# A change to a kernel

A Trainium2 kernel in Tile. Each change is traced through the code before it is run; then its result is given, and at the end why.

## The inputs

From the reference program:

~~~python
D_MODEL = 1024
BATCH = 1
SEQ = 1024
DEPTH = 1
GRID_W = 64
D_MIX = D_MODEL
D_CONV = D_MIX // 2
D_ATTN = D_MIX - D_CONV
HEAD_DIM = 64
N_HEADS = D_ATTN // HEAD_DIM
CONV_WIDTH = 31
NA_ROWS = 8
NA_COLS = 16
D_FF = -(-8 * D_MODEL // (3 * 256)) * 256
D_IN = 2 * D_CONV + 3 * D_ATTN
EPS = 1e-6
kernel_name = "hybrid_conformer_conv_neighbourhood_attn_block"
_drawn_inputs = setup_inputs
def setup_inputs(seed: int = 0) -> dict:
    key = jax.random.key(seed)
    ks = jax.random.split(key, 16)
    f32 = jnp.float32
    n = lambda k, shape, s: (jax.random.normal(k, shape, f32) * s).astype(f32)
    return {
        "x": n(ks[0], (BATCH, SEQ, D_MODEL), 1.0),
        "norm1_g": 1.0 + n(ks[1], (DEPTH, D_MODEL), 0.02),
        "w_in": n(ks[2], (DEPTH, D_MODEL, D_IN), D_MODEL ** -0.5),
        "q_norm_g": 1.0 + n(ks[3], (DEPTH, HEAD_DIM), 0.02),
        "k_norm_g": 1.0 + n(ks[4], (DEPTH, HEAD_DIM), 0.02),
        "rpb": n(ks[5], (DEPTH, N_HEADS, 2 * NA_ROWS - 1, 2 * NA_COLS - 1), 0.1),
        "dw_kernel": n(ks[6], (DEPTH, CONV_WIDTH, D_CONV), CONV_WIDTH ** -0.5),
        "dw_bias": n(ks[7], (DEPTH, D_CONV), 0.02),
        "conv_ln_g": 1.0 + n(ks[8], (DEPTH, D_CONV), 0.02),
        "conv_ln_b": n(ks[9], (DEPTH, D_CONV), 0.02),
        "w_out": n(ks[10], (DEPTH, D_MIX, D_MODEL), D_MIX ** -0.5),
        "norm2_g": 1.0 + n(ks[11], (DEPTH, D_MODEL), 0.02),
        "w_gate": n(ks[12], (DEPTH, D_MODEL, D_FF), D_MODEL ** -0.5),
        "w_up": n(ks[13], (DEPTH, D_MODEL, D_FF), D_MODEL ** -0.5),
        "w_down": n(ks[14], (DEPTH, D_FF, D_MODEL), D_FF ** -0.5),
    }
def setup_inputs(seed=0):
    import zlib
    import numpy as np
    out = dict(_drawn_inputs(seed))
    spreads = {}
    factors = {'norm1_g': 5.151,
     'q_norm_g': 8.0,
     'k_norm_g': 8.0,
     'rpb': 5.783,
     'dw_bias': 11.391,
     'conv_ln_g': 19.796,
     'conv_ln_b': 19.197,
     'norm2_g': 4.093}
    for name, (base, spread) in spreads.items():
        noise = np.random.default_rng([zlib.crc32(name.encode()), seed]).standard_normal(out[name].shape)
        drawn = base * np.exp(spread * noise) if base else spread * noise
        out[name] = __import__('jax').numpy.asarray(drawn.astype(out[name].dtype))
    for name, factor in factors.items():
        out[name] = (out[name] * factor).astype(out[name].dtype)
    return out
~~~

## The kernel

This version passes the check below. Parts that the changes do not touch are left out, as marked.

~~~python
import numpy as np
import concourse.bass as bass
import concourse.tile as tile
from concourse import bacc, bass_utils, mybir
F32 = mybir.dt.float32
F32R = mybir.dt.float32r
I32 = mybir.dt.int32
AF = mybir.ActivationFunctionType
OP = mybir.AluOpType
PSUM = bass.MemoryType.PSUM
P = 128
D = 1024
S = 1024
KB = D // P
DC = 512
NH = 8
HD = 64
CW = 31
FF = 2816
FB = FF // P
EPS = 1e-6
NEG = -1e30
GW = 64
AR = 12
SIDE = ((16, 17, 18, 19, 20, 21, 22),) * 2 + ((16, 17, 18, 19, 20, 21, 22, 23, 24),) + (tuple(range(16, 28)),)
WIN = ((0, 24, 8), (8, 32, 0), (24, 32, 0), (40, 24, 0))
def layout(v):
    f = {k: np.asarray(a)[0] for k, a in v.items()}
    w_in = f["w_in"]
    ag = w_in[:, :2 * DC].reshape(KB, P, 8, P).transpose(2, 1, 0, 3)
    qkv = w_in[:, 2 * DC:].reshape(4, 2, P, 3, 512).transpose(3, 0, 2, 1, 4)
    gu = np.stack([f["w_gate"], f["w_up"]]).reshape(2, KB, P, FB, P).transpose(3, 0, 2, 1, 4)
    order = [m + h * FB // 2 for m in range(FB // 2) for h in range(2)]
    gs = gu[order[:4]].reshape(4, 2, P, 2, 512)
    wq = f["w_out"].reshape(2, 2, 2, P, 2, 512)[::-1].transpose(0, 4, 1, 3, 2, 5)
    pairs = [(k, d) for k in range(2) for d in range(2)]
    w4, g4 = [np.stack(w) for w in ([wq[k, d] for k, d in pairs], [gs[:, d, :, k] for k, d in pairs])]
    wd = f["w_down"].reshape(FB, P, D)
    par = np.concatenate([
        f["norm1_g"].reshape(KB, P).T,
        f["dw_kernel"].reshape(CW, 4, P).transpose(2, 1, 0).reshape(P, 4 * CW),
        f["dw_bias"].reshape(4, P).T,
        f["conv_ln_g"].reshape(4, P).T,
        f["conv_ln_b"].reshape(4, P).T,
        np.concatenate([f["q_norm_g"]] * 2)[:, None],
        np.concatenate([f["k_norm_g"]] * 2)[:, None],
    ], axis=1)
    out = {
        "x": f["x"],
        "xt": f["x"].T.reshape(4, 2, P, 2, 512).transpose(3, 0, 2, 1, 4),
        "ag": ag.reshape(8, P, KB * P),
        "qkv": qkv.reshape(3, 4, P, 1024),
        "w4": w4.reshape(4, P, 2048),
        "g4": g4.reshape(4, P, 2048),
        "gu": gu.reshape(FB, 2, P, KB * P),
        "wd": wd,
        "g2": f["norm2_g"][None],
        "rpb": f["rpb"],
        "par": par,
    }
    return {k: np.ascontiguousarray(a) for k, a in out.items()}
def body(tc, a):
    from contextlib import ExitStack
    with ExitStack() as ctx:
        build(ctx, tc, a)
def build(ctx, tc, a):
    nc = tc.nc
    pe, act, dve, pool = nc.tensor, nc.scalar, nc.vector, nc.gpsimd
    sb = ctx.enter_context(tc.tile_pool(name="sb", bufs=1))
    ps = ctx.enter_context(tc.tile_pool(name="ps", bufs=1, space=PSUM))
    ctx.enter_context(tc.manual_schedule())
    dr = ctx.enter_context(tc.tile_pool(name="dr", bufs=1, space=bass.MemoryType.DRAM))
    def T(tag, shape, bufs, name, dt=F32):
        return sb.tile(shape, dt, tag=tag, bufs=bufs, name=name)
    def G(name, dt=F32):
        return T("G", [P, 1024], 22, name, dt)
    def R(name):
        return T("R", [P, 1024], 3, name)
    def H(name, dt=F32):
        return T("H", [P, 4096], 6, name, dt)
    def ST(name, dt=F32):
        return T("st", [P, 512], 5, name, dt)
    def SM(name, n=8):
        return T("sm", [P, 8], 16, name)[:, :n]
    def lr(w):
        return w[:, :512], w[:, 512:]
    def mm(name):
        return ps.tile([P, 512], F32, tag="mm", bufs=4, name=name)
    def tp(name):
        return ps.tile([P, 512], F32, tag="tp", bufs=2, name=name)
    def cv(name):
        return ps.tile([P, 1024], F32, tag="cv", bufs=1, name=name)
    def split(hi, lo, src, sub=(pool,)):
        act.copy(hi, src)
        n = src.shape[-1] // len(sub)
        for i, eng in enumerate(sub):
            sl = slice(i * n, (i + 1) * n)
            eng.tensor_tensor(*[w[..., sl] for w in (lo, src, hi.bitcast(F32))], OP.subtract)
    def mac(acc, l, r, start, stop):
        (lh, ll), (rh, rl) = l, r
        pe.matmul(acc, lh, rh, start=start, stop=False, skip_group_check=True)
        pe.matmul(acc, lh, rl, start=False, stop=False, skip_group_check=True)
        pe.matmul(acc, ll, rh, start=False, stop=stop, skip_group_check=True)
    woven = []
    def weave():
        if woven:
            woven.pop(0)()
    def unravel():
        while woven:
            weave()
    chunks, raws = [], {}
    pos = [0, 0]
    pending = []
    def want(src, name, dst, sub=(pool,), more=None):
        chunks.append((src, name, dst, sub, more))
    def add():
        if pending:
            pool.dma_start(*pending.pop(0), accum_op=OP.add)
    def issue():
        if pos[0] < len(chunks):
            src, name, _, _, more = chunks[pos[0]]
            raws[pos[0]] = R(name + "r")
            d = raws[pos[0]]
            if len(src.shape) == 3:
                d = d.rearrange("p (k m) -> p k m", k=src.shape[1])
            nc.sync.dma_start(d, src)
            if more is not None:
                pending.append((d, more))
            pos[0] += 1
    def take(n=1, ahead=True):
        for _ in range(n):
            i = pos[1]
            while pos[0] <= i:
                issue()
            _, _, dst, sub, _ = chunks[i]
            hi, lo = dst()
            split(hi, lo, raws.pop(i), sub)
            pos[1] += 1
            if ahead and pos[0] < i + 4:
                issue()
    def take_parts(jobs, n=4, sub=pool):
        i = pos[1]
        hi, lo = chunks[i][2]()
        w = 1024 // n
        def part(o):
            sl = slice(o, o + w)
            split(hi[:, sl], lo[:, sl], raws[i][:, sl], (sub,))
            if o + w == 1024:
                raws.pop(i)
                issue()
        pos[1] += 1
        jobs.extend(lambda o=o: part(o) for o in range(0, 1024, w))
    def g_pair(name, into):
        def dst():
            hl = (G(name + "h", F32R), G(name + "l", F32R))
            into.append(hl)
            return hl
        return dst
# ... lines 159 to 168 left out
    BLK = {"B11": 0, "B12": 1, "B21": 2, "B22": 3}
    SUM = {"P3": ("B12", "B22"), "P4": ("P2", "B21")}
    pw = {(w, n): dr.tile([P, 2048], F32, name=w + n) for w in ("w4", "g4") for n in ("P1", "P2")}
    wq = {}
    def block(w, n):
        return pw[w, n] if n in ("P1", "P2") else a[w][BLK[n]]
    def sum_step(w, n, m):
        if m in ("B12", "P1"):
            nc.scalar.dma_start(pw[w, n], block(w, m))
        else:
            pool.dma_start(pw[w, n], block(w, m), accum_op=OP.add, max_dma_last_dim=2048)
    at_step = {n + k: (w, *args) for k, w in enumerate(("w4", "g4"))
               for n, args in ((5, ("P1", "B12")), (8, ("P1", "B11")), (24, ("P2", "P1")), (32, ("P2", "B22")))}
    def wq_dst(n, j):
        def dst():
            if j == 0:
                wq[n] = H(f"w{n}", F32R)
            return [wq[n][:, o + j * 1024:o + j * 1024 + 1024] for o in (0, 2048)]
        return dst
    for n in ("B11", "P3", "P4", "P2", "P1", "B21", "B22"):
        for j in range(2):
            src, *more = [block("w4", m)[64 * j:64 * j + 64].rearrange("r (h e) -> (r h) e", h=2) for m in SUM.get(n, (n,))]
            want(src, f"{n}{j}", wq_dst(n, j), more=more[0] if more else None)
    hT = [[H(f"hT{h}{w}", F32R).rearrange("p (k s) -> p k s", s=512) for w in range(2)] for h in range(2)]
    x_t, xr = {}, {}
    FIRST, SECOND, ALL = slice(0, 256), slice(256, 512), slice(0, 512)
    def load_x(t):
        x_t[t] = G(f"x{t}")
        nc.sync.dma_start(x_t[t], a["x"][t * P:(t + 1) * P, :])
    def load_xt(h, kp, sl):
        if (h, kp) not in xr:
            xr[h, kp] = G(f"xt{h}{kp}").rearrange("p (k s) -> p k s", s=512)
        nc.sync.dma_start(xr[h, kp][:, :, sl], a["xt"][h, kp][:, :, sl])
    for kp in range(4):
        load_xt(0, kp, FIRST)
        if kp < 3:
            issue()
    ones = ST("ones")[:, :P]
    ident = T("ident", [P, P], 1, "ident")
    par = T("par", [P, 146], 1, "par")
    nc.scalar.dma_start(par, a["par"])
    g1 = par[:, 0:8]
    dwk = par[:, 8:132].rearrange("p (c t) -> p c t", t=CW)
    dwb, lng, lnb = par[:, 132:136], par[:, 136:140], par[:, 140:144]
    qg, kg = par[:, 144:145], par[:, 145:146]
    eps = T("eps", [P, 1], 1, "eps")
    dve.memset(eps, EPS)
    warm = SM("warm", 1)
    act.activation(warm, eps, AF.Sqrt)
    pool.memset(ones, 1.0)
    pool.affine_select(ident, ones, pattern=[[-1, P]], compare_op=OP.is_equal, fill=0.0,
                       base=0, channel_multiplier=1)
    qgs = T("qgs", [P, 1], 1, "qgs")
    dve.tensor_scalar(qgs, qg, HD ** -0.5, None, op0=OP.mult)
    t1 = [dr.tile([NH, 16, 15, ncol], F32, name=f"t1{ty}") for ty, ncol in enumerate((24, 32, 24))]
    tf = {(rh, ty): dr.tile([8, 16, NH, AR * t1[ty].shape[-1]], F32, name=f"tf{rh}{ty}")
          for rh in range(2) for ty in range(3)}
    def rstd_of(ss, scale, name):
        n = ss.shape[-1]
        sd = SM(name + "d", n)
        act.activation(sd, ss, AF.Sqrt, bias=eps, scale=scale)
        r = SM(name + "r", n)
        dve.reciprocal(r, sd)
        return r
    r1 = T("r1", [P, 8], 1, "r1")
    def h_split(h, k, sl):
        src = xr[h, k // 2][:, k % 2, sl]
        hi, lo = [w[:, k, sl] for w in hT[h]]
        act.activation(hi, src, AF.Copy, scale=g1[:, k:k + 1])
        dve.scalar_tensor_tensor(lo, src, g1[:, k:k + 1], hi.bitcast(F32), OP.mult, OP.subtract)
    def bn_sum(t, ss=None):
        st, mv = T("bn", [P, 2, 6], 2, f"sb{t}"), SM(f"sv{t}", 2)
        ss = SM(f"s1{t}", 1) if ss is None else ss
        for i in range(2):
            dve.bn_stats(st[:, i], x_t[t][:, i * 512:(i + 1) * 512])
        dve.bn_aggr(mv, st)
        dve.scalar_tensor_tensor(ss, mv[:, 0:1], mv[:, 0:1], mv[:, 1:2], OP.mult, OP.add)
        return ss, 1.0
    def sq_sum(t):
        ss = SM(f"s1{t}", 1)
        act.activation(cv(f"j{t}"), x_t[t], AF.Square, accum_out=ss)
        return ss, 1.0 / D
    def stats1(t):
        ss, scale = (bn_sum if t % 2 else sq_sum)(t)
        sd = SM(f"sd1{t}", 1)
        act.activation(sd, ss, AF.Sqrt, bias=eps, scale=scale)
        dve.reciprocal(r1[:, t:t + 1], sd)
    rb = []
    def r_rows(h):
        if not rb:
            rb.append(G("rb"))
        pt = tp(f"rb{h}")
        for i in range(4):
            pe.transpose(pt[:, i * P:(i + 1) * P], r1[:, 4 * h + i:4 * h + i + 1].to_broadcast([P, P]), ident)
        dve.tensor_copy(rb[0][:, h * 512:(h + 1) * 512], pt)
    def nat(n, t):
        z = mm(f"z{n}{t}")
        h, o = divmod(t * P, 512)
        for k in range(KB):
            mac(z, [q[:, k, o:o + P] for q in hT[h]],
                [q[:, (k % 2) * 512:(k % 2) * 512 + 512] for q in wn[n][k // 2]], k == 0, k == KB - 1)
            weave()
        return z
    u = []
    def span(t):
        lo, hi = max(0, 15 - t), min(S, S + 15 - t)
        return slice(lo, hi), slice(lo + t - 15, hi + t - 15)
    def conv_taps():
        for c in range(4):
            while len(u) <= c or not u[c][1]:
                yield False
            uc = u[c][0]
            acc = cv(f"cv{c}")
            dve.tensor_scalar(acc, uc, dwk[:, c, 15:16], dwb[:, c:c + 1], op0=OP.mult, op1=OP.add)
            yield True
            for t in range(CW):
                if t != 15 and t not in SIDE[c]:
                    o, i = span(t)
                    dve.scalar_tensor_tensor(acc[:, o], uc[:, i], dwk[:, c, t:t + 1], acc[:, o], OP.mult, OP.add)
                    yield True
            for _ in range(2 * len(SIDE[c])):
                if len(aside) <= c or not aside[c][1]:
                    side()
            dve.tensor_tensor(uc, acc, aside[c][0], OP.add)
            yield True
    aside = []
    def side_taps():
        for c in range(4):
            while len(u) <= c or not u[c][1]:
                yield
            uc = u[c][0]
            pa = G(f"pa{c}")
            aside.append([pa, False])
            for n, t in enumerate(SIDE[c]):
                o, i = span(t)
                if n == 0:
                    pool.memset(pa[:, S - 1:], 0.0)
                    act.activation(pa[:, o], uc[:, i], AF.Copy, scale=dwk[:, c, t:t + 1])
                else:
                    pr = G(f"pr{c}{t}")
                    act.activation(pr[:, o], uc[:, i], AF.Copy, scale=dwk[:, c, t:t + 1])
                    pool.tensor_tensor(pa[:, o], pa[:, o], pr[:, o], OP.add)
                aside[c][1] = n == len(SIDE[c]) - 1
                yield
    sides = side_taps()
    def side():
        next(sides, None)
    conv = conv_taps()
    def pump(n):
        for _ in range(n):
            if not next(conv, False):
                return
    qT, kT = H("qT").rearrange("p (c s) -> p c s", s=S), H("kT").rearrange("p (c s) -> p c s", s=S)
    def head_sq(n, t, z):
        sq, ss = ST(f"sq{n}{t}"), SM(f"s{n}{t}")
        r = r1[:, t:t + 1]
        if n == 0 or t < 4:
            act.activation(sq, z, AF.Square, scale=r)
            if n == 0:
                pump(1)
            dve.tensor_reduce(ss, sq.rearrange("p (h d) -> p h d", d=HD), mybir.AxisListType.X, OP.add)
        else:
            for h in range(NH):
                act.activation(sq[:, h * HD:(h + 1) * HD], z[:, h * HD:(h + 1) * HD], AF.Square, scale=r,
                               accum_out=ss[:, h:h + 1])
        sd = SM(f"d{n}{t}")
        act.activation(sd, ss, AF.Sqrt, bias=eps, scale=1.0 / HD)
        return sd
    def head_scale(n, t, z, sd):
        r = SM(f"r{n}{t}")
        dve.reciprocal(r, sd)
        dve.tensor_scalar(r, r, r1[:, t:t + 1], None, op0=OP.mult)
        zn = ST(f"zn{n}{t}")
        dve.tensor_tensor(zn.rearrange("p (h d) -> p h d", d=HD), z.rearrange("p (h d) -> p h d", d=HD),
                          r[:, :, None].to_broadcast([P, NH, HD]), OP.mult)
        return zn
    def head_T(n, t, zn):
        pt = tp(f"zt{n}{t}")
        for c in range(4):
            pe.transpose(pt[:, c * P:(c + 1) * P], zn[:, c * P:(c + 1) * P], ident)
        if n == 0:
            q5 = qT.rearrange("p c (h b i j) -> p c h b i j", h=2, b=4, j=16)
            p5 = pt.rearrange("p (c i b j) -> p c i b j", c=4, i=2, j=16)
            for i in range(2):
                act.activation(q5[:, :, t // 4, :, 2 * (t % 4) + i, :], p5[:, :, i], AF.Copy, scale=qgs)
        else:
            act.activation(kT[:, :, t * P:(t + 1) * P], pt.rearrange("p (c s) -> p c s", s=P), AF.Copy, scale=kg)
    vd = dr.tile([S, 512], F32, name="vd")
    def value_out(t, z):
        vs = ST(f"vs{t}")
        act.activation(vs, z, AF.Copy, scale=r1[:, t:t + 1])
        nc.scalar.dma_start(vd[t * P:(t + 1) * P, :], vs)
    pend = []
    n_steps = [0]
    def step(post=None, n_taps=4):
        n_steps[0] += 1
        if n_steps[0] in at_step:
            sum_step(*at_step[n_steps[0]])
        todo = pend[:]
        pend.clear()
        if post is not None:
            pend.append(post)
        behind()
        for f in todo:
            f(n_taps)
        if not todo:
            pump(n_taps)
        side()
    def head_post(n, t, z):
        def f(n_taps):
            sd = head_sq(n, t, z)
            pump(1 if n == 0 else 2)
            zn = head_scale(n, t, z, sd)
            pump(1)
            woven.extend([lambda: None] * 7)
            woven.append(lambda: head_T(n, t, zn))
            if n == 0:
                side()
        return f
    def glu_step(c, h, part, accs, extra=None):
        acc = accs[part] = mm(f"gl{c}{h}{part}")
        w = [q.rearrange("p (k m) -> p k m", m=P) for q in wag[1 - part, c][0]]
        for k in range(KB):
            mac(acc, [q[:, k, :] for q in w], [q[:, k, :] for q in hT[h]], k == 0, k == KB - 1)
            weave()
        if extra:
            extra(0)
        def gate(n_taps):
            sg = accs["sg"] = ST(f"sg{c}{h}")
            row = rb[0][:, h * 512:(h + 1) * 512]
            dve.tensor_tensor(sg, acc, row, OP.mult)
            act.activation(sg, sg, AF.Sigmoid)
            dve.tensor_tensor(sg, sg, row, OP.mult)
            pump(n_taps - 1)
        def val(n_taps):
            if h == 0:
                u.append([G(f"u{c}"), False])
            dve.tensor_tensor(u[c][0][:, h * 512:(h + 1) * 512], acc, accs["sg"], OP.mult)
            u[c][1] = h == 1
            pump(3)
        step((gate, val)[part])
    aside_dma = []
    def bias_tables():
        neg = G("neg")
        pool.memset(neg, NEG)
        def fill1(ty):
            n = 15 * t1[ty].shape[-1]
            nc.sync.dma_start(t1[ty].rearrange("h j u b -> (h j) (u b)"), neg[:, :n])
        def fill2(rh, ty):
            n = 3 * AR * t1[ty].shape[-1] if ty != 1 else 2 * AR * 32
            for o in range(0, NH * AR * t1[ty].shape[-1], n):
                w = min(n, NH * AR * t1[ty].shape[-1] - o)
                nc.sync.dma_start(tf[rh, ty].rearrange("i j h c -> (i j) (h c)")[:, o:o + w], neg[:, :w])
        def run(ty, j):
            b0, shift = ((max(j - 8, 0), 15), (j, 7), (min(j, 8), 7))[ty]
            o = b0 - j + shift
            nc.sync.dma_start(t1[ty][:, j, :, b0:b0 + 16], a["rpb"][:, :, o:o + 16])
        def rows_of(rh, ty, i):
            ncol = t1[ty].shape[-1]
            a0 = max(i - 4, 0) if rh == 0 else min(i, 4)
            u0 = a0 - i + (7 if rh == 0 else 3)
            nc.sync.dma_start(tf[rh, ty][i, :, :, a0 * ncol:(a0 + 8) * ncol],
                              t1[ty][:, :, u0:u0 + 8, :].rearrange("h j u b -> j h (u b)"))
        for ty in (0, 2, 1):
            fill1(ty)
        for ty in (0, 2, 1):
            aside_dma.extend(lambda ty=ty, j=j: run(ty, j) for j in range(16))
            for rh in range(2):
                aside_dma.append(lambda rh=rh, ty=ty: fill2(rh, ty))
        for ty in (0, 2, 1):
            for rh in range(2):
                aside_dma.extend(lambda rh=rh, ty=ty, i=i: rows_of(rh, ty, i) for i in range(8))
    def behind(n=6):
        for _ in range(n):
            if aside_dma:
                aside_dma.pop(0)()
    def project(n, t, post):
        z = nat(n, t)
        step(post(n, t, z))
    zs = [mm(f"z1{t}") for t in range(2)]
    for kp in range(4):
        parts = []
        take_parts(parts, 2, dve)
        for j in range(2):
            h_split(0, 2 * kp + j, FIRST)
            parts[j]()
        if kp == 0:
            for q in range(4):
# ... lines 457 to 470 left out
    stats1(1)
    pend.extend(head_post(1, t, zs[t]) for t in range(2))
    project(1, 2, head_post)
    stats1(2)
# ... lines 475 to 482 left out
    r_rows(0)
    for k in range(4):
        h_split(1, k, ALL)
    accs = {}
    glu_step(0, 0, 0, accs)
    for k in range(4, KB):
        h_split(1, k, ALL)
    ss = SM("s14", 4)
    for t in range(4, 8):
        bn_sum(t, ss[:, t - 4:t - 3])
    act.activation(ss, ss, AF.Sqrt, bias=eps)
    dve.reciprocal(r1[:, 4:], ss)
    glu_step(0, 0, 1, accs)
    bias_tables()
    accs = {}
    glu_step(0, 1, 0, accs)
    glu_step(0, 1, 1, accs, lambda _: r_rows(1))
    for t in range(4, 8):
        project(1, t, head_post)
        if t in (4, 6):
            take()
    for c in range(1, 4):
        for h in range(2):
            accs = {}
            for part in range(2):
                glu_step(c, h, part, accs)
                if c < 3 and part == 0 or c == 3 and (h, part) != (1, 1):
                    take(2 if c == 3 and h == part == 0 else 1)
    for t in range(8):
        project(0, t, head_post)
        if t % 2 == 0:
            take()
    def table(rh, ty):
        n = AR * t1[ty].shape[-1]
        src = tf[rh, ty].rearrange("i j h c -> (i j) (h c)")
        if rh == 0 and ty == 0:
            parts = [(G(f"tab{k}")[:, :n * min(3, NH - 3 * k)], 3 * k) for k in range(3)]
        else:
            parts = [(H(f"tab{rh}{ty}")[:, :NH * n], 0)]
        heads = []
        for w, h0 in parts:
            nc.sync.dma_start(w, src[:, h0 * n:h0 * n + w.shape[-1]])
            heads += [w[:, o:o + n] for o in range(0, w.shape[-1], n)]
        return heads
    vwt, vw = {}, {}
    def load_vw(cb, g):
        c0, ncol, _ = WIN[cb]
        if g % 2 == 0:
            vwt[cb, g // 2] = G(f"vw{cb}{g}").rearrange("p (g d) -> p g d", d=512)
        vw[cb, g] = vwt[cb, g // 2][:4 * ncol, g % 2, :]
        nc.sync.dma_start(vw[cb, g], vd.rearrange("(r c) d -> r c d", c=GW)[g * 4:g * 4 + 4, c0:c0 + ncol, :])
    k4 = kT.rearrange("p c (r w) -> p c r w", w=GW)
    order = [(rh, cb) for cb in (0, 3, 1, 2) for rh in range(2)]
    tab, es, pTs, os_, at, sums, pp = {}, {}, {}, {}, {}, {}, {}
    def score_mm(i):
        s_, hp = divmod(i, 4)
        rh, cb = order[s_]
        t = rh * 4 + cb
        c0, ncol, _ = WIN[cb]
        out = []
        for hh in range(2):
            s = mm(f"s{i}{hh}")[:, :AR * ncol]
            pe.matmul(s, qT[hh * HD:(hh + 1) * HD, hp, t * P:(t + 1) * P],
                      k4[hh * HD:(hh + 1) * HD, hp, rh * 4:rh * 4 + AR, c0:c0 + ncol], start=True, stop=True)
            out.append(s)
        return out
    def score_exp(i, ss):
        s_, hp = divmod(i, 4)
        rh, cb = order[s_]
        n = AR * WIN[cb][1]
        e = es[i] = G(f"e{i}").rearrange("p (h n) -> p h n", h=2)[:, :, :n]
        rs = SM(f"rs{i}", 2)
        for hh in range(2):
            mx = SM(f"mx{i}{hh}", 1)
            dve.tensor_tensor_reduce(out=e[:, hh], in0=ss[hh], in1=tab[rh, cb][2 * hp + hh], scale=-1.0,
                                     scalar=3.0e38, op0=OP.add, op1=OP.min, accum_out=mx)
            act.activation(e[:, hh], e[:, hh], AF.Exp, bias=mx, scale=-1.0, accum_out=rs[:, hh:hh + 1])
        sums[i] = rs
    def score_norm(i):
        rs = sums.pop(i)
        dve.reciprocal(rs, rs)
        for hh in range(2):
            pool.tensor_scalar(es[i][:, hh], es[i][:, hh], rs[:, hh:hh + 1], 1.0, op0=OP.mult, op1=OP.mult)
    def flip(i):
        s_, hp = divmod(i, 4)
        m = 4 * WIN[order[s_][1]][1]
        pp[i] = cv(f"p{i}")
        for hh in range(2):
            pt = pp[i][:, hh * 512:hh * 512 + 384]
            for g in range(3):
                pe.transpose(pt[:m, g * P:(g + 1) * P], es[i][:, hh, g * m:(g + 1) * m], ident)
        pTs[i] = G(f"pT{i}").rearrange("p (n h q) -> p n h q", h=2, q=P)[:m, :3]
    def flip_out(i, hh):
        m = pTs[i].shape[0]
        (dve.tensor_copy, act.copy)[hh](pTs[i][:, :, hh], pp[i][:m, hh * 512:hh * 512 + 384].rearrange(
            "p (n q) -> p n q", q=P))
    def weigh(i):
        s_, hp = divmod(i, 4)
        rh, cb = order[s_]
        if hp == 0:
            os_[s_] = tp(f"o{s_}").rearrange("p (c q) -> p c q", c=4)
        for g in range(3):
            for hh in range(2):
                c = (2 * hp + hh) * HD
                pe.matmul(os_[s_][hh * HD:(hh + 1) * HD, hp], vw[cb, rh + g][:, c:c + HD], pTs[i][:, g, hh],
                          start=g == 0, stop=g == 2)
    rowf, diff, a11 = [], [], {}
    def evac_hi(s_):
        rh, cb = order[s_]
        if rh == 0:
            if not rowf:
                rowf.extend(G(f"rf{j}").rearrange("p (c b q) -> p c b q", c=2, b=4) for j in range(2))
            for j in range(2):
                act.copy(rowf[j][:, :, cb], os_[s_][:, 2 * j:2 * j + 2])
        else:
            a11[cb] = [w.rearrange("p (c q) -> p c q", c=4) for w in lr(G(f"a11{cb}", F32R))]
            act.copy(a11[cb][0], os_[s_])
    def evac_lo(s_, js=(0, 1)):
        rh, cb = order[s_]
        if rh == 0:
            return
        if not diff:
            diff.extend(G(f"df{j}").rearrange("p (c b q) -> p c b q", c=2, b=4) for j in range(2))
        for j in js:
            cs = slice(2 * j, 2 * j + 2)
            hi, lo = [w[:, cs] for w in a11[cb]]
            dve.tensor_tensor(lo, os_[s_][:, cs], hi.bitcast(F32), OP.subtract)
            dve.tensor_tensor(diff[j][:, :, cb], os_[s_][:, cs], rowf[j][:, :, cb], OP.subtract)
    def value(t):
        z = nat(2, t)
        step(lambda n_taps: (value_out(t, z), pump(n_taps)))
    jobs = []
    def load_window(cb):
        for g in range(4):
            load_vw(cb, g)
    for t in range(6):
        value(t)
        if t == 2:
            while aside_dma:
                behind()
            tab[0, 0] = table(0, 0)
        if t == 3:
            tab[1, 0] = table(1, 0)
            tab[0, 3] = table(0, 2)
    pump(200)
    act.activation(warm, eps, AF.Exp)
    s0 = score_mm(0)
    value(6)
    for g in range(3):
        load_vw(0, g)
    score_exp(0, s0)
    s1 = score_mm(1)
    value(7)
    score_norm(0)
    score_exp(1, s1)
    step()
    load_vw(0, 3)
    load_window(3)
    tab[1, 3] = table(1, 2)
    xd = dr.tile([S, D], F32, name="xd")
    x2, xn, qop = {}, {}, {}
    def lhs(p, c, cb):
        if p == "n1":
            return [w[:, c] for w in a11[cb]]
        q, o = qop[LHS[p]], c * 512 + cb * P
        return [q[:, o:o + P], q[:, 2048 + o:2048 + o + P]]
    LHS = {"n7": "Q3", "n4": "A22", "n6": "Q2", "n5": "Q1", "n2": "A12", "n3": "Q4"}
    RHS = {"n1": "B11", "n7": "P3", "n4": "P4", "n6": "P2", "n5": "P1", "n2": "B21", "n3": "B22"}
    CB = (0, 3, 1, 2)
    def proj(p, cb, acc, cs=range(4), start=True):
        w = wq[RHS[p]]
        for c in cs:
            mac(acc, lhs(p, c, cb), [w[:, o + c * 512:o + c * 512 + 512] for o in (0, 2048)],
                start and c == 0, c == 3)
            weave()
    def q_split(n, f, j, eng):
        if j == 0:
            qop[n] = H(n, F32R)
        split(*[qop[n][:, o + j * 1024:o + j * 1024 + 1024] for o in (0, 2048)],
              f[j].rearrange("p c b q -> p (c b q)"), (eng,))
    wide = [None] * 3
    def four(name):
        n = len(wide)
        wide.append(lr(cv(name)) if n % 4 == 0 else wide[n - 2] if n % 4 == 2 else None)
        return tp(name) if n % 2 else wide[n][n % 4 // 2]
    def conv_T(t):
        y = mm(f"y{t}")
        for c in range(4):
            pe.transpose(y[:, c * P:(c + 1) * P], u[c][0][:, t * P:(t + 1) * P], ident)
        return y
    mvs = par[:, 8:24].rearrange("p (t n) -> p t n", n=2)
    rc = par[:, 24:32]
    def conv_norm(t):
        y = conv_T(t)
        st6 = SM(f"bs{t}", 6)
        dve.bn_stats(st6, y)
        dve.bn_aggr(mvs[:, t], st6)
        if t % 2 == 0:
            xh.extend(lr(G(f"xh{t}")))
        act.copy(xh[t], y)
    def rsqrt(out, v, name):
        n = v.shape[-1]
        w, g, q = SM(name + "w", n), SM(name + "g", n), SM(name + "q", n)
        dve.tensor_scalar(w, v, EPS, None, op0=OP.add)
# ... lines 687 to 696 left out
    def conv_scale(t, eng):
        eng.tensor_scalar(xh[t], xh[t], mvs[:, t, 0:1], rc[:, t:t + 1], op0=OP.subtract, op1=OP.mult)
    def conv_silu(h, c):
        y = four(f"z{h}{c}")
        for i in range(4):
            pe.transpose(y[:, i * P:(i + 1) * P], xh[4 * h + i][:, c * P:(c + 1) * P], ident)
        act.activation(y, y, AF.Silu, bias=lnb[:, c:c + 1], scale=lng[:, c:c + 1])
        n = ("A22", "A12")[h]
# ... lines 705 to 715 left out
    def conv_diff(h, c, y4):
        tiles = lambda w: w.rearrange("p (b i j) -> p i b j", b=4, j=16)
        d, r = [tiles(w[c // 2][:, c % 2].rearrange("p b q -> p (b q)")) for w in (diff, rowf)]
        dve.tensor_tensor(d, y4, d, OP.subtract if h else OP.add)
        if h == 0:
            dve.tensor_tensor(r, r, y4, OP.subtract)
    def rows(ap, t):
        rh, cb = divmod(t, 4)
        return ap.rearrange("(h i w) d -> h i w d", h=2, w=GW)[rh, :, cb * 16:cb * 16 + 16, :]
    def load_x2(t):
        x2[t] = G(f"x2{t}")
        nc.sync.dma_start(x2[t], rows(a["x"], t))
    def add_x(t):
        return lambda: pool.dma_start(x2[t], rows(a["x"], t), accum_op=OP.add)
    def put(t, d, acc, op=OP.add, eng=dve):
        w = x2[t][:, d * 512:(d + 1) * 512]
        eng.tensor_tensor(w, w, acc, op)
    xh, pb = [], {}
    def fill(*cs):
        if 0 not in pb:
            pb[0] = mm("n10")
        proj("n1", 0, pb[0], cs)
    def read(p, cb):
        acc = pb[cb]
        if p == "n1":
            x2[4 + cb] = G(f"x2{4 + cb}")
            l, r = lr(x2[4 + cb])
            act.copy(l, acc)
            dve.tensor_scalar(r, acc, -1.0, None, op0=OP.mult)
        elif p == "n7":
# ... lines 746 to 803 left out
    def norm2(t):
        nc.sync.dma_start(xd[t * P:(t + 1) * P, :], x2[t])
        ss = SM(f"s2{t}", 1)
        act.activation(cv(f"jk{t}"), x2[t], AF.Square, accum_out=ss)
        sd2[t] = SM(f"r2{t}d", 1)
        act.activation(sd2[t], ss, AF.Sqrt, bias=eps, scale=1.0 / D)
    def norm2_out(t):
        r = SM(f"r2{t}r", 1)
        dve.reciprocal(r, sd2[t])
        xn[t] = G(f"xn{t}")
        dve.scalar_tensor_tensor(xn[t], x2[t], r, g2b, OP.mult, OP.mult)
    HK, QF = KB // 2, FB // 2
    raws2, top, tsum = {}, {}, {}
    ms = [m + h * QF for m in range(QF) for h in range(2)]
    SRC = {"m6": "P2", "m5": "P1", "m7": "P3", "m3": "B22", "m4": "P4"}
# ... lines 819 to 821 left out
    def next_raw():
        if queue:
            n, j = key = queue.pop(0)
            raws2[key] = R(f"gu{n}{j}")
            if n in SRC:
                d = raws2[key].rearrange("p (i e) -> p i e", i=2)
                src, *more = [block("g4", m)[64 * j:64 * j + 64].rearrange("(i r) (h e) -> (r h) i e", i=2, h=4)
                              for m in SUM.get(SRC[n], (SRC[n],))]
                nc.sync.dma_start(d, src)
                if more:
                    later[n_prep[1] + 2] = (d, more[0])
            else:
                nc.sync.dma_start(raws2[key], a["gu"][ms[n], j or 0])
    def t_sums(i, ns):
        (b11, b21), (b12, b22) = lr(raws2[i, 0]), lr(raws2[i, 1])
        for n in ns:
            if n in (1, 3):
                tsum[i, n // 2] = G(f"ts{i}{n}")
            p1, p2 = lr(tsum[i, 0])
            o, l, r = ((p1, b11, b12), (p2, p1, b22), (None, b12, b22), (None, p2, b21))[n - 1]
            dve.tensor_tensor(lr(tsum[i, 1])[n - 3] if o is None else o, l, r, OP.add)
    ORDER = ("m1", "m6", "m2", "m5", "m7", "m3", "m4")
# ... lines 844 to 847 left out
    def prep(n=1):
        for _ in range(n):
            if not tasks:
                return
            n_prep[1] += 1
# ... lines 853 to 856 left out
            if i < 4:
                key = (i, None) if p in ("m1", "m2") else (p, i // 2)
                src = lr(raws2[key])[p == "m2" if p in ("m1", "m2") else i % 2]
                last = p == "m2" or p in SRC and i % 2
            else:
# ... lines 862 to 864 left out
                n = {"m5": 0, "m6": 1, "m7": 2, "m4": 3}.get(p)
                src = lr(raws2[i, b[0]])[b[1]] if b else lr(tsum[i, n // 2])[n % 2]
                last = p in ("m2", "m3")
            split(*top[i, p], src, (pool,))
            if last:
                next_raw()
    h2 = []
    sn, sop, xT = {}, {}, {}
    def s_sum(t, ns, eng):
        (x11, x12), (x21, x22) = lr(xT[t]), lr(xT[t + 4])
        for n in ns:
# ... lines 876 to 878 left out
            if n == 4:
                if not s4:
                    s4.extend(G(f"s4{j}").rearrange("p (k s) -> p k s", s=512) for j in range(2))
                for j in range(2):
                    eng.tensor_tensor(s4[j][:, :, t * P:(t + 1) * P], *[w[:, j * 256:(j + 1) * 256].rearrange(
# ... lines 884 to 888 left out
    def s_rows(n, t):
        return {"S1": lambda: sn[t][:, :512], "S2": lambda: sn[t][:, 512:], "S3": lambda: xT[t + 4][:, :512],
                "A22": lambda: xT[t + 4][:, 512:]}[n]()
    def s_split(n, t, eng=dve):
        if n == "S4":
# ... lines 894 to 897 left out
            return
        if n not in sop:
            q = H(n, F32R).rearrange("p (w k s) -> p w k s", w=2, s=512)
            sop[n] = [[q[:, h, i] for i in range(HK)] for h in range(2)]
# ... lines 902 to 905 left out
    def turn(t, j):
        if not h2:
            h2.extend(H(f"h2{w}", F32R).rearrange("p (k s) -> p k s", s=512) for w in range(2))
        pt = (tp, mm)[j](f"t2{t}{j}")
        for i in range(4):
            kb = 4 * j + i
            pe.transpose(pt[:, i * P:(i + 1) * P], xn[t][:, kb * P:(kb + 1) * P], ident)
        if j == 0:
            xT[t] = G(f"xT{t}")
        w = lr(xT[t])[j]
        if t < 4:
            hi, lo = [q[:, 4 * j:4 * j + 4, t * P:(t + 1) * P] for q in h2]
            p3 = pt.rearrange("p (k s) -> p k s", s=P)
            act.copy(hi, p3)
            act.copy(w, pt)
            rest.append(lambda: dve.tensor_tensor(lo, p3, hi.bitcast(F32), OP.subtract))
        else:
            act.copy(w, pt)
    g2b = G("g2b")
    nc.sync.dma_start(g2b, a["g2"].to_broadcast([P, D]))
    skip = lambda: None
    cs = {}
    def weaves(n, **at):
        row = [[] for _ in range(n)]
        for k, fs in at.items():
            row[int(k[1:])].extend(fs if isinstance(fs, (list, tuple)) else [fs])
        woven.extend(lambda fs=fs: [f() for f in fs] for fs in row)
    def QS(n, f, j, eng):
        return lambda: q_split(n, f, j, eng)
    def C(h, c):
        return lambda: conv_silu(h, c)
    def N(t):
        return lambda: norm2_out(t)
    def U(t, j):
        return lambda: turn(t, j)
    def SS(t, *ns, eng=dve):
        return lambda: s_sum(t, ns, eng)
    def SP(n, t, eng=dve):
        return lambda: s_split(n, t, eng)
    lo2 = lambda: rest.pop(0)()
    def group(p, cbs=CB):
        for cb in cbs:
            more = p in ("n7", "n5")
            if not more:
                pb[cb] = mm(f"{p}{cb}")
            proj(p, cb, pb[cb], start=not more)
            read(p, cb)
    for cb in CB:
# ... lines 954 to 964 left out
    group("n5")
    while pos[0] < len(chunks):
        issue()
    for _ in range(3):
# ... lines 969 to 991 left out
    }
    assert not pending
    sd = dr.tile([QF, P, 7 * 512], F32, name="sd")
    LEFT = {"m1": "A11", "m2": "A12", "m3": "S4", "m4": "A22", "m5": "S1", "m6": "S2", "m7": "S3"}
    gt, bank, sl, u2, late = {}, {}, {}, {}, []
    def product(i, p):
        w = {"m1": "A", "m2": "A", "m7": "D", "m4": "D"}.get(p, "B")
        if p in ("m1", "m6", "m7"):
            bank[i, w] = (tp if w == "D" else mm)(f"{w}{i}")
        acc, (th, tl), s = bank[i, w], top.pop((i, p)), sop[LEFT[p]]
        for k in range(HK):
            mac(acc, [q[:, k * P:(k + 1) * P] for q in (th, tl)], [s[h][k] for h in range(2)],
                k == 0 and p in ("m1", "m6", "m7"), k == HK - 1)
            weave()
        return acc
    def evac(i, p, acc):
# ... lines 1008 to 1010 left out
        if p == "m1":
            act.copy(l, acc)
        elif p == "m6":
            u2[i] = ST(f"u2{i}")
# ... lines 1015 to 1032 left out
            def f():
                dve.tensor_tensor(r, acc, r, OP.mult)
                keep(i, 1, r)
            late.append(f)
    kept = {}
    def keep(i, j, w):
        k, h = divmod(i, 2)
        kept[h, j] = w
        if (j, h) != (1, 0):
            c = {(0, 0): 4, (0, 1): 5, (1, 1): 6}[j, h]
            nc.sync.dma_start(sd[k][:, c * 512:(c + 1) * 512], w)
        seen.add((i, j))
        if all((2 * k + hh, jj) in seen for hh in range(2) for jj in range(2)):
            g11, g21, g12, g22 = kept[0, 0], kept[0, 1], kept[1, 0], kept[1, 1]
            q = [G(f"sd{k}{n}") for n in range(2)]
            (s1, s2), (s3, s4) = lr(q[0]), lr(q[1])
            def f(n):
                o, x, y, op = ((s1, g21, g22, OP.add), (s2, s1, g11, OP.subtract),
                               (s3, g11, g21, OP.subtract), (s4, g12, s2, OP.subtract))[n]
                dve.tensor_tensor(o, x, y, op)
                if n in (1, 3):
                    nc.sync.dma_start(sd[k][:, n // 2 * 1024:n // 2 * 1024 + 1024], q[n // 2])
            extra.extend(lambda n=n: f(n) for n in range(4))
    seen, extra = set(), []
    SEQ = ("m1", "m2", "m6", "m5", "m7", "m3", "m4")
    COL = {"m1": 4, "m2": 5, "m6": 1, "m5": 0, "m7": 2, "m3": 3, "m4": 6}
    items = [(p, k) for p in SEQ for k in range(QF)]
    wd, sraw, blk, t2, ops, om = {}, {}, {}, {}, {}, {}
    def load_wd(k, h):
        if k not in wd:
            wd[k] = G(f"wd{k}")
        nc.sync.dma_start(wd[k][:, h * 512:(h + 1) * 512], a["wd"][k, :, h * 512:(h + 1) * 512])
    def load_item(n):
        if n >= len(items):
            return
        p, k = items[n]
        if n % 2 == 0:
            sraw[n // 2] = R(f"sr{n}")
        w = lr(sraw[n // 2])[n % 2]
        nc.sync.dma_start(w, sd[k][:, COL[p] * 512:(COL[p] + 1) * 512])
        if p == "m1":
            load_wd(k, 0)
# ... lines 1075 to 1079 left out
    def t2_at(k):
        if 0 not in t2:
            t2[0] = H("t2")
        return (t2[0] if k < 8 else om["m1"])[:, k % 8 * 512:k % 8 * 512 + 512]
    def prep_item(n):
        if n >= len(items):
            return
        p, k = items[n]
# ... lines 1088 to 1098 left out
        if p == "m4":
            dve.tensor_tensor(w2[:, :512], w2[:, :512], t2_at(k), OP.subtract)
        src = {"m1": lambda: w1[:, :512], "m2": lambda: w2[:, :512], "m3": lambda: w2[:, 512:],
               "m4": lambda: w2[:, :512], "m5": lambda: w1[:, :512], "m7": lambda: w1[:, 512:],
               "m6": lambda: t2_at(k)}[p]()
        split(q[:, 0], q[:, 1], lr(sraw[n // 2])[n % 2], (dve,))
        split(q[:, 2], q[:, 3], src, (dve,))
        ops[n] = q
    def prep_items(n):
        for _ in range(n):
            prep_item(n_prep[0])
            n_prep[0] += 1
    for n, (i, p) in enumerate(products):
        if n in plan:
            weaves(HK, **plan[n])
# ... lines 1114 to 1129 left out
    GA = [mm(f"A{t}d") for t in range(4)]
    GB = [tp("B0d"), tp("B1d"), *lr(cv("B2d"))]
    res = {}
    def load_res(p, t):
        tok, d = {"m2": (0, 0), "m3": (0, 1), "m4": (1, 0), "m7": (1, 1)}[p]
        res[p, t] = ST(f"res{p}{t}")
        nc.sync.dma_start(res[p, t], xd[(4 * tok + t) * P:(4 * tok + t + 1) * P, d * 512:(d + 1) * 512])
    def store(p, t, w):
        tok, d = {"m2": (0, 0), "m3": (0, 1), "m4": (1, 0), "m7": (1, 1)}[p]
        (nc.scalar if p == "m4" else nc.sync).dma_start(
            rows(a["out"], 4 * tok + t)[:, :, d * 512:(d + 1) * 512], w)
    def quarter(w, o, t):
        return w[:, o + t * 512:o + t * 512 + 512]
# ... lines 1143 to 1161 left out
    def add_res(p, t):
        w = {"m7": quarter(om["u"], 2048, t), "m3": quarter(om["m1"], 2048, t), "m4": quarter(om["u"], 0, t)}[p]
        pool.tensor_tensor(w, w, res[p, t], OP.add)
    def down(n, t):
        p, k = items[n]
        acc, q = (GA if p in ("m1", "m2", "m7", "m4") else GB)[t], ops[n]
        mac(acc, [q[:, h, t * P:(t + 1) * P] for h in range(2)], [q[:, 2 + h] for h in range(2)],
            k == 0 and p in ("m1", "m6", "m7"), k == QF - 1)
# ... lines 1170 to 1192 left out
def kernel(**inputs):
    arrays = layout(inputs)
    nc = bacc.Bacc("TRN2", target_bir_lowering=False, num_devices=1)
    aps, ins = {}, {}
    for k, v in arrays.items():
        ins[f"in_{k}"] = v
        aps[k] = nc.dram_tensor(f"in_{k}", v.shape, mybir.dt.from_np(v.dtype), kind="ExternalInput").ap()
    aps["out"] = nc.dram_tensor("out_0_dram", (S, D), F32, kind="ExternalOutput").ap()
    with tile.TileContext(nc) as tc:
        body(tc, aps)
    r = bass_utils.run_bass_kernel_spmd(nc, [ins], core_ids=[0])
    return r.results[0]["out_0_dram"][None]
~~~

## The check

Each version is built for the chip and then run in the instruction-level simulator with its race detector on. The run must end, and the outputs must be finite and agree with the reference within bounds. A version can fail by a data race, a semaphore race, a deadlock, NaN or inf, wrong values, a read of memory that it has not written, or a refusal by the build. The simulator fills memory that was never written with NaN and refuses most reads of bytes that still belong to an earlier tile. Tile gives a tile its slot at its first write; tiles of one tag take their slots in the order in which the code first writes them, while other ready work may be reordered; a deadlock over slots is found when the kernel is built. The race detector takes semaphore waits and drains, with what follows from them, as order. Queue order serves between TensorE's matmuls and transposes, except in the row-tile case below; on another engine it does not order a compute instruction's write after an earlier compute instruction's read, whatever the distance. It also counts as data races, when nothing orders them, two engines on one PSUM bank and 32-partition quadrant, reads included; two matmuls from different row tiles of one tiling mode into one bank and quadrant; and two Pool instructions in which different Q7 cores both read or both write the same 16 partitions, the cores being counted from each operand's start partition. A wait on an engine's compute instruction covers its earlier compute instructions. Most reads of SBUF or PSUM bytes last written under another tensor's name are refused, padding included.

## Change 1, to the kernel above

~~~diff
--- before.py
+++ after.py
@@ -21,9 +21,10 @@
 EPS = 1e-6
 NEG = -1e30
 GW = 64
-AR = 12
+AR = ((11, 12, 12), (12, 12, 12))
+KIND = (0, 1, 1, 2)
 SIDE = ((16, 17, 18, 19, 20, 21, 22),) * 2 + ((16, 17, 18, 19, 20, 21, 22, 23, 24),) + (tuple(range(16, 28)),)
-WIN = ((0, 24, 8), (8, 32, 0), (24, 32, 0), (40, 24, 0))
+WIN = ((0, 23), (8, 31), (24, 31), (40, 24))
 def layout(v):
     f = {k: np.asarray(a)[0] for k, a in v.items()}
     w_in = f["w_in"]
@@ -220,8 +221,8 @@
                        base=0, channel_multiplier=1)
     qgs = T("qgs", [P, 1], 1, "qgs")
     dve.tensor_scalar(qgs, qg, HD ** -0.5, None, op0=OP.mult)
-    t1 = [dr.tile([NH, 16, 15, ncol], F32, name=f"t1{ty}") for ty, ncol in enumerate((24, 32, 24))]
-    tf = {(rh, ty): dr.tile([8, 16, NH, AR * t1[ty].shape[-1]], F32, name=f"tf{rh}{ty}")
+    t1 = [dr.tile([NH, 16, 15, ncol], F32, name=f"t1{ty}") for ty, ncol in enumerate((23, 31, 24))]
+    tf = {(rh, ty): dr.tile([8, 16, NH, AR[rh][ty] * t1[ty].shape[-1]], F32, name=f"tf{rh}{ty}")
           for rh in range(2) for ty in range(3)}
     def rstd_of(ss, scale, name):
         n = ss.shape[-1]
@@ -415,9 +416,10 @@
             n = 15 * t1[ty].shape[-1]
             nc.sync.dma_start(t1[ty].rearrange("h j u b -> (h j) (u b)"), neg[:, :n])
         def fill2(rh, ty):
-            n = 3 * AR * t1[ty].shape[-1] if ty != 1 else 2 * AR * 32
-            for o in range(0, NH * AR * t1[ty].shape[-1], n):
-                w = min(n, NH * AR * t1[ty].shape[-1] - o)
+            one = AR[rh][ty] * t1[ty].shape[-1]
+            n = (2 if ty == 1 else 3) * one
+            for o in range(0, NH * one, n):
+                w = min(n, NH * one - o)
                 nc.sync.dma_start(tf[rh, ty].rearrange("i j h c -> (i j) (h c)")[:, o:o + w], neg[:, :w])
         def run(ty, j):
             b0, shift = ((max(j - 8, 0), 15), (j, 7), (min(j, 8), 7))[ty]
@@ -513,7 +515,7 @@
         if t % 2 == 0:
             take()
     def table(rh, ty):
-        n = AR * t1[ty].shape[-1]
+        n = AR[rh][ty] * t1[ty].shape[-1]
         src = tf[rh, ty].rearrange("i j h c -> (i j) (h c)")
         if rh == 0 and ty == 0:
             parts = [(G(f"tab{k}")[:, :n * min(3, NH - 3 * k)], 3 * k) for k in range(3)]
@@ -526,11 +528,31 @@
         return heads
     vwt, vw = {}, {}
     def load_vw(cb, g):
-        c0, ncol, _ = WIN[cb]
-        if g % 2 == 0:
+        c0, ncol = WIN[cb]
+        if (cb, g // 2) not in vwt:
             vwt[cb, g // 2] = G(f"vw{cb}{g}").rearrange("p (g d) -> p g d", d=512)
         vw[cb, g] = vwt[cb, g // 2][:4 * ncol, g % 2, :]
         nc.sync.dma_start(vw[cb, g], vd.rearrange("(r c) d -> r c d", c=GW)[g * 4:g * 4 + 4, c0:c0 + ncol, :])
+    SPLIT = 125
+    v00 = []
+    def load_v00(j):
+        if not v00:
+            w = G("v00").rearrange("p (g d) -> p g d", d=512)
+            v00.extend((w[:SPLIT, 0], w[:, 1]))
+        src = vd.rearrange("(r c) d -> r c d", c=GW)
+        ncol = WIN[0][1]
+        r, c = divmod(SPLIT, ncol)
+        if j == 0:
+            nc.sync.dma_start(v00[0][:r * ncol], src[:r, :ncol, :])
+            nc.sync.dma_start(v00[0][r * ncol:], src[r, :c, :])
+        else:
+            nc.sync.dma_start(v00[1][:ncol - c], src[r, c:ncol, :])
+            nc.sync.dma_start(v00[1][ncol - c:], src[r + 1:AR[0][0], :ncol, :])
+    def parts(rh, cb):
+        m = 4 * WIN[cb][1]
+        if rh == cb == 0:
+            return [(0, P, v00[0]), (SPLIT, SPLIT + P, v00[1])]
+        return [(g * m, g * m + m, vw[cb, rh + g]) for g in range(3)]
     k4 = kT.rearrange("p c (r w) -> p c r w", w=GW)
     order = [(rh, cb) for cb in (0, 3, 1, 2) for rh in range(2)]
     tab, es, pTs, os_, at, sums, pp = {}, {}, {}, {}, {}, {}, {}
@@ -538,18 +560,18 @@
         s_, hp = divmod(i, 4)
         rh, cb = order[s_]
         t = rh * 4 + cb
-        c0, ncol, _ = WIN[cb]
+        c0, ncol = WIN[cb]
         out = []
         for hh in range(2):
-            s = mm(f"s{i}{hh}")[:, :AR * ncol]
+            s = mm(f"s{i}{hh}")[:, :AR[rh][KIND[cb]] * ncol]
             pe.matmul(s, qT[hh * HD:(hh + 1) * HD, hp, t * P:(t + 1) * P],
-                      k4[hh * HD:(hh + 1) * HD, hp, rh * 4:rh * 4 + AR, c0:c0 + ncol], start=True, stop=True)
+                      k4[hh * HD:(hh + 1) * HD, hp, rh * 4:rh * 4 + AR[rh][KIND[cb]], c0:c0 + ncol], start=True, stop=True)
             out.append(s)
         return out
     def score_exp(i, ss):
         s_, hp = divmod(i, 4)
         rh, cb = order[s_]
-        n = AR * WIN[cb][1]
+        n = AR[rh][KIND[cb]] * WIN[cb][1]
         e = es[i] = G(f"e{i}").rearrange("p (h n) -> p h n", h=2)[:, :, :n]
         rs = SM(f"rs{i}", 2)
         for hh in range(2):
@@ -565,27 +587,28 @@
             pool.tensor_scalar(es[i][:, hh], es[i][:, hh], rs[:, hh:hh + 1], 1.0, op0=OP.mult, op1=OP.mult)
     def flip(i):
         s_, hp = divmod(i, 4)
-        m = 4 * WIN[order[s_][1]][1]
+        cuts = parts(*order[s_])
         pp[i] = cv(f"p{i}")
         for hh in range(2):
-            pt = pp[i][:, hh * 512:hh * 512 + 384]
-            for g in range(3):
-                pe.transpose(pt[:m, g * P:(g + 1) * P], es[i][:, hh, g * m:(g + 1) * m], ident)
-        pTs[i] = G(f"pT{i}").rearrange("p (n h q) -> p n h q", h=2, q=P)[:m, :3]
+            for g, (l, r, _) in enumerate(cuts):
+                o = hh * 512 + g * P
+                pe.transpose(pp[i][:r - l, o:o + P], es[i][:, hh, l:r], ident)
+        pTs[i] = G(f"pT{i}").rearrange("p (n h q) -> p n h q", h=2, q=P)[:cuts[0][1], :len(cuts)]
     def flip_out(i, hh):
-        m = pTs[i].shape[0]
-        (dve.tensor_copy, act.copy)[hh](pTs[i][:, :, hh], pp[i][:m, hh * 512:hh * 512 + 384].rearrange(
+        m, n = pTs[i].shape[:2]
+        (dve.tensor_copy, act.copy)[hh](pTs[i][:, :, hh], pp[i][:m, hh * 512:hh * 512 + n * P].rearrange(
             "p (n q) -> p n q", q=P))
     def weigh(i):
         s_, hp = divmod(i, 4)
         rh, cb = order[s_]
         if hp == 0:
             os_[s_] = tp(f"o{s_}").rearrange("p (c q) -> p c q", c=4)
-        for g in range(3):
+        cuts = parts(rh, cb)
+        for g, (_, _, v) in enumerate(cuts):
             for hh in range(2):
                 c = (2 * hp + hh) * HD
-                pe.matmul(os_[s_][hh * HD:(hh + 1) * HD, hp], vw[cb, rh + g][:, c:c + HD], pTs[i][:, g, hh],
-                          start=g == 0, stop=g == 2)
+                pe.matmul(os_[s_][hh * HD:(hh + 1) * HD, hp], v[:, c:c + HD], pTs[i][:v.shape[0], g, hh],
+                          start=g == 0, stop=g == len(cuts) - 1)
     rowf, diff, a11 = [], [], {}
     def evac_hi(s_):
         rh, cb = order[s_]
@@ -628,15 +651,16 @@
     act.activation(warm, eps, AF.Exp)
     s0 = score_mm(0)
     value(6)
-    for g in range(3):
-        load_vw(0, g)
+    for j in range(2):
+        load_v00(j)
     score_exp(0, s0)
     s1 = score_mm(1)
     value(7)
     score_norm(0)
     score_exp(1, s1)
     step()
-    load_vw(0, 3)
+    for g in range(1, 4):
+        load_vw(0, g)
     load_window(3)
     tab[1, 3] = table(1, 2)
     xd = dr.tile([S, D], F32, name="xd")
~~~

### Trace

1. Hunks in order.
- `AR` becomes a table, `AR[0][0] = 11`, all others 12; `KIND` maps cb to table type; `WIN` widths become 23, 31, 31, 24.
- DRAM `t1` widths become 23, 31, 24; `tf[rh, ty]` last dim is `AR[rh][ty] * ncol`.
- `fill2` chunking uses `one`; it reads `neg` (tag G).
- `table`: `n` per type; tags G and H.
- `load_vw`: allocation test by key; new `load_v00` (G tile `v00`, four sync DMAs from `vd`); new function `parts`.
- `score_mm`, `score_exp`: score width and `k4` rows (tag mm, G).
- `flip`, `flip_out`, `weigh`: cuts come from `parts` (tags cv, G, tp).
- Main sequence: `load_v00(0..1)` replaces `load_vw(0, 0..2)`; `load_vw(0, 1..3)` follows `step()`.

2. Name `parts`. Does the new function collide with `parts = []` in the earlier `for kp` loop of `build`? That list is handed to `take_parts` as `jobs` and consumed by `parts[j]()` inside the loop, before the `def`. The `parts` in `table` is assigned there, so it is local. Whether the lines left out rebind the name cannot be seen.

3. Window coverage. With 8 rows and 16 columns per query, clamped to a 16 × 64 grid:
- cb 0, query columns 0..15: start `max(j - 8, 0)` at most 7, end 23. Width 23 suffices.
- cb 1, 2: `b0 = j` at most 15, end 31. `k4` columns 8..38 and 24..54.
- cb 3: `min(j, 8)`, end 24, unchanged.
- rh 0 rows: `a0 = max(i - 4, 0)` at most 3, end 11. `rows_of` writes up to `(3 + 8) * 23 = 253`, the exact last dim of `tf[0, 0]`.
- rh 1: `a0` at most 4, end 12.
Every key a query needs stays inside its window.

4. Fills. `fill1`: 345, 465, 360 columns of `neg`, all under 1024. `fill2(0, 0)`: one = 253, n = 759, total 2024; o = 0, 759, 1518 with w = 759, 759, 506. `(1, 0)`: 276, n = 828, last w = 552. ty 1: 372, n = 744, four chunks, 2976. ty 2: 864, 864, 576. Each `tf` is written whole before `rows_of`. In `table(0, 0)` the three G parts are 759, 759, 506 wide; type 1 takes 2976 of an H tile's 4096. Head width matches `score_exp`'s n: 253, 276, 372, 288.

5. Score matmul. Output `[:, :253]` for (0, 0): 11 × 23 moving elements against 253 columns, one bank. `qT` and `kT` are `H("qT")` with default F32, not F32R, so these are plain fp32 matmuls; the Trainium skill, PSUM — Partial Sum Buffer, sets the limit at 512 fp32 columns per output, and 253, 276, 372 meet it. Its even-length warning concerns 1- and 2-byte transposes; `es` is fp32. Is an odd column count refused? The Trainium skill does not say, so a small build risk is carried forward.

6. `load_v00`. `divmod(125, 23) = (5, 10)`.
- j = 0: partitions 0..114 get rows 0..4, 23 columns; partitions 115..124 get row 5, columns 0..9. Keys 0..124.
- j = 1: partitions 0..12 get row 5, columns 10..22; partitions 13..127 get rows 6..10, 115 tokens. Keys 125..252.
Columns 0..511 hold `v00[0]`, columns 512..1023 hold `v00[1]`; the four destinations are disjoint. Partitions 125..127 of the first half stay unwritten, and `weigh` reads `v[:, c:c + HD]` on 125 partitions only. The rank mismatch between destination and source has element counts that agree: 115 × 512 each side.

7. Are those `vd` rows written? Rows 0..10 are tokens up to 10 × 64 + 22 = 662, tile 5. `value(5)` leaves its `value_out` in `pend`; `value(6)` calls `step`, which runs it, and `load_v00` follows `value(6)`. `load_vw(0, 3)` needs tile 7, flushed by the bare `step()` just above it. Tile draws the DMA waits from these traced accesses.

8. `flip` for (0, 0). Cuts (0, 128) and (125, 253). Both transposes read written columns of `es`, whose width is 253, and write 128 partitions at o = 0, 128 and 512, 640. `cuts[0][1] = 128`, n = 2, so `flip_out` reads `pp[:128, 0:256]` and `pp[:128, 512:768]`, all written under `p{i}`. This is why the first cut runs to 128. hh 0 and hh 1 sit in the two separate banks of `cv`, one engine each. For the other blocks m = 92, 124, 96; three cuts end at 276, 372, 288; `flip_out` reads `[:m]`, exactly the partitions written.

9. `weigh` for (0, 0). Are keys 125..127 counted twice? g = 0 contracts `pTs[i][:125, 0, hh]` against `v00[0]`, keys 0..124; g = 1 contracts 128 rows, keys 125..252, matching step 6. The slice `[:v.shape[0]]` drops the overlap. Both operands start at partition 0, so K = 125 and K = 128 start on the same array row and round to four row groups. `start` falls on g = 0 for each hh, whose outputs lie in partitions 0..63 and 64..127, different quadrants, so one group's start leaves the other's bits alone; `stop` falls on g = 1.

10. Other values. For (1, 0), keys are rows 4..15 and `vw[0, 1..3]` holds rows 4..15 at 92 partitions each. The key test allocates `vwt[0, 0]` at g = 1 and `vwt[0, 1]` at g = 2; g = 3 reuses it. `load_window` starts at g = 0 and behaves as before. For rh 0 with cb 1..3, row 11 is masked by NEG and gets weight zero.

11. Slots of tag G, 22 bufs. Before: two tiles for cb 0. Now three: `v00`, `vwt[0, 0]`, `vwt[0, 1]`. Live after `load_window(3)`: `u0..3` (4), `tab0..2` (3), `e0`, `e1` (2), value tiles (5), total 14; `rb`, `neg`, `pa` and the split weights have had their last readers by then. The `pT`, further `e`, `rf`, `df`, `a11` tiles and later windows come in the attention loop, which is left out, so the peak cannot be formed. `v00` is released after `weigh(3)`, the end of block (0, 0), together with `tab0..2`; the extra slot is held only during the first four items, when 8 slots remain for `e`, `pT` and `rf`. No tag grows in bytes.

12. Weighing. No certain fault turned up in the printed lines. The residual risks, in order met: a build refusal over odd widths or the partition-offset DMAs (step 5, 6), a slot deadlock on G (step 11), and an unseen use of `WIN`, `AR` or `parts`. The riskiest new access is the PSUM read in `flip_out` of 128 partitions for block (0, 0), closed by the cut `(0, P, v00[0])`, with the double count closed by `pTs[i][:v.shape[0], g, hh]`. The version is expected to pass.

Verdict before the run: it passes the check (chance of passing: 77 in 100).

### Result

The version passed the check. It also gave the right result on a Trainium2 chip.

## Why change 1 passed

A near version read memory that it had not written, or went out of bounds:

~~~text
RuntimeError: Attempt to read data for psum tensor p8_2435 (id: 101) accessed memory that's potentially conflicting with
  - cv3_1840 (line 92, 
~~~

From that version to this one (the hunks that bear on the fault; 3 others are left out):

~~~diff
--- before.py
+++ after.py
@@ -22,5 +22,6 @@
 NEG = -1e30
 GW = 64
-AR = (11, 12)
+AR = ((11, 12, 12), (12, 12, 12))
+KIND = (0, 1, 1, 2)
 SIDE = ((16, 17, 18, 19, 20, 21, 22),) * 2 + ((16, 17, 18, 19, 20, 21, 22, 23, 24),) + (tuple(range(16, 28)),)
 WIN = ((0, 23), (8, 31), (24, 31), (40, 24))
@@ -547,10 +548,10 @@
         else:
             nc.sync.dma_start(v00[1][:ncol - c], src[r, c:ncol, :])
-            nc.sync.dma_start(v00[1][ncol - c:], src[r + 1:AR[0], :ncol, :])
+            nc.sync.dma_start(v00[1][ncol - c:], src[r + 1:AR[0][0], :ncol, :])
     def parts(rh, cb):
-        n, m = AR[rh] * WIN[cb][1], 4 * WIN[cb][1]
+        m = 4 * WIN[cb][1]
         if rh == cb == 0:
-            return [(0, P, v00[0]), (SPLIT, n, v00[1])]
-        return [(g * m, min(n, g * m + m), vw[cb, rh + g][:min(n - g * m, m)]) for g in range(3)]
+            return [(0, P, v00[0]), (SPLIT, SPLIT + P, v00[1])]
+        return [(g * m, g * m + m, vw[cb, rh + g]) for g in range(3)]
     k4 = kT.rearrange("p c (r w) -> p c r w", w=GW)
     order = [(rh, cb) for cb in (0, 3, 1, 2) for rh in range(2)]
@@ -563,7 +564,7 @@
         out = []
         for hh in range(2):
-            s = mm(f"s{i}{hh}")[:, :AR[rh] * ncol]
+            s = mm(f"s{i}{hh}")[:, :AR[rh][KIND[cb]] * ncol]
             pe.matmul(s, qT[hh * HD:(hh + 1) * HD, hp, t * P:(t + 1) * P],
-                      k4[hh * HD:(hh + 1) * HD, hp, rh * 4:rh * 4 + AR[rh], c0:c0 + ncol], start=True, stop=True)
+                      k4[hh * HD:(hh + 1) * HD, hp, rh * 4:rh * 4 + AR[rh][KIND[cb]], c0:c0 + ncol], start=True, stop=True)
             out.append(s)
         return out
@@ -571,5 +572,5 @@
         s_, hp = divmod(i, 4)
         rh, cb = order[s_]
-        n = AR[rh] * WIN[cb][1]
+        n = AR[rh][KIND[cb]] * WIN[cb][1]
         e = es[i] = G(f"e{i}").rearrange("p (h n) -> p h n", h=2)[:, :, :n]
         rs = SM(f"rs{i}", 2)
~~~

The most fragile place is the PSUM read in `flip_out`, `pp[i][:m, hh * 512:hh * 512 + n * P]`: one partition count, `cuts[0][1]`, serves every cut, while `flip` writes only `pp[i][:r - l, o:o + P]`. The simulator refuses most reads of bytes last written under another tile's name, this copy's included, the rule the message reports. So every cut must be as tall as the first.

Here `parts` guarantees it. Block (0, 0) has cuts (0, 128) and (125, 253), both 128 tall; all others use `(g * m, g * m + m, ...)`, which needs 12 rows, and `AR` gives 11 only to (0, 0).

The near version used 11 rows for all of rh 0. `p8` is item 8, `order[2]` = (0, 3): n = 264, m = 96, third cut (192, 264), 72 partitions. `flip_out` read 96. Partitions 72..95 of columns 256..383 were written by items 4..7 (m = 92) only up to 91, so 92..95 likely still belonged to `cv3`, the tile the message names, in the single `cv` slot.

From the code, `weigh` slices `[:v.shape[0]]` and would drop those stale rows, so the near version is likely harmless on a chip (not run).

The trace in hindsight. The forecast was right. Step 8 decided it: it checked that each cut writes every partition `flip_out` reads, 128 for (0, 0) and m = 92, 124, 96 with cuts ending at 276, 372, 288. That is the access the near version broke. Step 9 closed the overlap of keys 125..127.

Step 11 is false in a detail. `tab0` holds heads 0..2, whose last reader is `score_exp(1)`, so it is no longer live after `load_window(3)`: by the step's own list 13 tiles are live, not 14, and 9 slots remain. Nor are `tab1` and `tab2` released with `v00`: their last readers are `score_exp(2)` and `score_exp(3)`, before `weigh(3)`. The error is on the safe side. 

Step 2 and step 11 rested on left-out lines; the count of free G slots in step 11 was an estimate, and the step left the peak open. The result settles these, and the doubts of steps 5 and 6: odd widths and partition-offset DMAs built, and G did not deadlock. Step 10 did not note that row 11 of rh 0 is what keeps the third cut at full height.

To carry over. When a change trims windows so that transposes into one PSUM tile may differ in partition count, compare each transpose's written height with the single height of the copy that evacuates the tile, for every block type and for the last cut.
